# A change to a kernel

A Trainium2 kernel in raw Bass. Each change is traced through the code before it is run; then its result is given, and at the end why.

## The inputs

From the reference program:

~~~python
D_MODEL = 1024
BATCH = 1
SEQ = 1024
DEPTH = 1
DEC_BATCH = 8
DEC_SEQ = 1
PAST_LEN = 8192
PAGE_SIZE = 128
GDN_HEAD_DIM = 128
GDN_WIDTH = D_MODEL // 2
GDN_HEADS = GDN_WIDTH // GDN_HEAD_DIM
GDN_CHUNK = 64
CONV_WIDTH = 4
S5_CH_PER_GROUP = 16
S5_WIDTH = D_MODEL - GDN_WIDTH
S5_GROUPS = S5_WIDTH // S5_CH_PER_GROUP
S5_STATE = 64
MIX_WIDTH = GDN_WIDTH + S5_WIDTH
QKV_WIDTH = 3 * GDN_WIDTH
IN_COLS = QKV_WIDTH + GDN_WIDTH + 2 * GDN_HEADS + S5_WIDTH
N_EXPERTS = 16
N_EXPERT_GROUPS = 4
EXPERTS_PER_GROUP = N_EXPERTS // N_EXPERT_GROUPS
TOP_K = 2
D_EXPERT = 256
NORM_EPS = 1e-6
kernel_name = 'hymba_gdn_s5_grouped_moe_step'
~~~

The reference program's inputs, by name, type and shape:

~~~text
x_prompt: float32 [1, 1024, 1024]
x_sample: float32 [8, 1, 1024]
c_prompt: float32 [1, 1024]
c_sample: float32 [8, 1024]
state_conv: float32 [1, 8, 3, 1536]
state_gdn: float32 [1, 8, 4, 128, 128]
state_s5_re: float32 [1, 8, 32, 64]
state_s5_im: float32 [1, 8, 32, 64]
norm1_g: float32 [1, 1024]
norm2_g: float32 [1, 1024]
w_ada: float32 [1, 1024, 6144]
b_ada: float32 [1, 6144]
w_in: float32 [1, 1024, 2568]
conv_w: float32 [1, 4, 1536]
a_log: float32 [1, 4]
dt_bias: float32 [1, 4]
gdn_norm_g: float32 [1, 128]
s5_lambda_re: float32 [1, 32, 64]
s5_lambda_im: float32 [1, 32, 64]
s5_log_dt: float32 [1, 32]
s5_b_re: float32 [1, 32, 64, 16]
s5_b_im: float32 [1, 32, 64, 16]
s5_c_re: float32 [1, 32, 16, 64]
s5_c_im: float32 [1, 32, 16, 64]
s5_d: float32 [1, 512]
s5_glu_w: float32 [1, 512, 512]
s5_glu_b: float32 [1, 512]
s5_norm_g: float32 [1, 512]
w_out: float32 [1, 1024, 1024]
w_router: float32 [1024, 16]
b_router: float32 [16]
w_gate: float32 [1, 16, 1024, 256]
w_up: float32 [1, 16, 1024, 256]
w_down: float32 [1, 16, 256, 1024]
final_g: float32 [1024]
~~~

## The kernel

This version passes the check below. Parts that the changes do not touch are left out, as marked.

~~~python
from contextlib import ExitStack
import concourse.bass as bass
from concourse import mybir
ALU = mybir.AluOpType
ACT = mybir.ActivationFunctionType
AX = mybir.AxisListType
F32 = mybir.dt.float32
I32 = mybir.dt.int32
U32 = mybir.dt.uint32
P = 128
D = 1024
KD = D // P
SEQ = 1024
NT = SEQ // P
DEC = 8
T = SEQ + DEC
HEADS = 4
GW = 512
QKV = 3 * GW
MQ = QKV // P
CW = 4
GROUPS = 32
CH = 16
# ... lines 24 to 28 left out
EPS = 1e-6
SEG = T // 3
PI2 = 6.283185307179586
class Steps:
    def __init__(self, sem, at):
        self.sem, self.at, self.n = sem, at, 0
    def did(self, ins, name=None):
        ins.then_inc(self.sem, 1)
        self.n += 1
        if name is not None:
            self.at[name] = self.n
    def wait(self, eng, name):
        eng.wait_ge(self.sem, self.at.get(name, 1))
    def drain(self, eng):
        if self.n:
            eng.wait_ge(self.sem, self.n)
def emit(nc, A, O, marks):
    ctx = ExitStack()
    def sem(name):
        return ctx.enter_context(nc.semaphore(name))
    def steps(name):
        return Steps(sem(name), marks.setdefault(name, {}))
    def dram(name, shape, dt=F32):
        return nc.dram_tensor(name, shape, dt, kind="Internal").ap()
    with ctx:
        sb = lambda name, shape, dt=F32: ctx.enter_context(nc.sbuf_tensor(name, shape, dt))
        ps = [ctx.enter_context(nc.psum_tensor(f"bank{i}", [P, 512], F32)) for i in range(8)]
        ident = sb("ident", [P, P])
        vecT = sb("vecT", [P, 117])
        modT = sb("modT", [P, 48, 9])
        hT = sb("hT", [P, KD, T])
        tail = sb("tail", [P, MQ, 3 + DEC])
        small = sb("small", [P, 64])
        cT = sb("cT", [P, KD, 9])
        B_ADA, N1G, N2G, CONVW, GNG, SNG = 0, 48, 56, 64, 112, 113
        def bc(ap, shape, axis=2):
            return ap.unsqueeze(axis).to_broadcast(shape)
        def room(flat):
            at = [0]
            def part(rows, *shape):
                size = 1
                for n in shape:
                    size *= n
                v = flat[0:rows, at[0]:at[0] + size]
                at[0] += size
                assert at[0] <= flat.shape[1]
                if len(shape) == 2:
                    v = v.rearrange("p (a b) -> p a b", b=shape[1])
                elif len(shape) == 3:
# ... lines 78 to 238 stand in the diff
        Vd = msb("Vd", [DEC, GW])
        NG = 8
        small_room = msb("small_room", [P, 3648])
        s5_room = room(small_room[:, :])
        D16 = s5_room(CH, GROUPS)
        Bb, B2 = s5_room(P, GROUPS, CH), s5_room(P, GROUPS, CH)
        Q1, Q2 = s5_room(P, 4, P), s5_room(P, 4, P)
        X0 = s5_room(P, GROUPS, DEC)
        J = s5_room(P, P)
        LC = s5_room(P, 2, GROUPS, LAGS + 1)
        LB = s5_room(P, 2, GROUPS, LAGS)
        rho, ph = s5_room(P, GROUPS), s5_room(P, 2, GROUPS)
        s5 = {n: A["s5_" + n][0] for n in ("lambda_re", "lambda_im", "log_dt", "b_re", "b_im", "c_re", "c_im", "d")}
# ... lines 252 to 260 stand in the diff
        big_up = msb("big_up", [P, P])
        bd = msb("bd", [P, 4, P])
        pick = msb("pick", [P, 8, 8])
        s2 = ctx.enter_context(ExitStack())
        w_ring = s2.enter_context(nc.sbuf_tensor("w_ring", [P, 2, KD, 512], F32))
        w_gates = s2.enter_context(nc.sbuf_tensor("w_gates", [P, KD, 8], F32))
        pre = s2.enter_context(nc.sbuf_tensor("pre", [P, 2, 3 + T], F32))
        convd = s2.enter_context(nc.sbuf_tensor("convd", [P, MQ, 3, DEC], F32))
        crows = s2.enter_context(nc.sbuf_tensor("crows", [3 * DEC, QKV], F32))
# ... lines 270 to 275 left out
        crow1, crow2 = scratch(P, 4, P), scratch(P, 4, P)
        x0row = scratch(P, 2, P)
        w4 = scratch(P, 12, GROUPS)
        gate_rows = scratch(8, T)
        s5_land, s5_x0, s5_c = sem("s5_land"), sem("s5_x0"), sem("s5_c")
        w_in_v = A["w_in"][0].rearrange("(k p) n -> p k n", p=P)
# ... lines 282 to 299 stand in the diff
                sp.dma_start(dtl[:, :], s5["log_dt"].unsqueeze(0).to_broadcast([P, GROUPS])).then_inc(s5_land, 16)
                sp.dma_start(drow[:, :], s5["d"].rearrange("(g c) -> g c", c=CH)).then_inc(s5_land, 16)
                b_re, b_im = (s5[n].rearrange("g p c -> p g c") for n in ("b_re", "b_im"))
                for dst, src in ((B1[0:ST], b_re), (B1[ST:P], b_im), (B2[0:ST], b_im), (B2[ST:P], b_re)):
                    sp.dma_start(dst, src).then_inc(s5_land, 16)
                c_re, c_im = (s5[n].rearrange("(q g) c p -> (g c) q p", q=4) for n in ("c_re", "c_im"))
                for dst, src in ((crow1[:, :, 0:ST], c_re), (crow1[:, :, ST:P], c_im), (crow2[:, :, 0:ST], c_im), (crow2[:, :, ST:P], c_re)):
                    sp.dma_start(dst, src).then_inc(s5_c, 16)
                for n, name in enumerate(("state_s5_re", "state_s5_im")):
                    sp.dma_start(x0row[:, :, n * ST:(n + 1) * ST], A[name][0].rearrange("(x b) g p -> (b g) x p", x=2)).then_inc(s5_x0, 16)
                dve.wait(sp, "newrows")
                sp.dma_start(O["conv_p"][0, 0], newrows[0:3, :]).then_inc(conv_out, 16)
                sp.dma_start(O["conv_s"][0, :, 2, :], newrows[3:11, :]).then_inc(conv_out, 16)
                sp.dma_start(O["conv_s"][0, :, 0:2, :], A["state_conv"][0, :, 1:3, :]).then_inc(conv_out, 16)
# ... lines 314 to 338 stand in the diff
                t.wait_ge(gate_land, 16)
                act.wait(t, f"pre{MQ - 2}")
                for x in range(3):
                    for k in range(KD):
                        mm = t.matmul(ps[x][0:8, 0:SEG], w_gates[:, k, :], hT[:, k, x * SEG:(x + 1) * SEG], start=(k == 0), stop=(k == KD - 1))
                pe.did(mm, "gate_rows")
                act.wait(t, f"pre{MQ - 1}")
                dve.wait(t, "conv_state")
# ... lines 347 to 355 left out
                for step in range(2):
                    q = 3 + step
                    t.wait_ge(w_land[q % 2], 16 * (q // 2 + 1))
                    for i in range(9):
# ... lines 360 to 373 left out
                        if b == 1:
                            dve.wait(t, "crow")
# ... lines 376 to 384 left out
                dve.wait(t, "gates")
                act.wait(t, "Q")
                for m in range(MQ):
                    dst = ps[4 + m // 4]
                    mm = t.transpose(dst[0:11, (m % 4) * P:(m % 4 + 1) * P], tail[:, m, :], ident[:, :])
# ... lines 390 to 397 stand in the diff
                        dve.wait(a, f"conv{m - 2}")
                    else:
                        pool.wait(a, "pad")
                    for s in range(3):
                        act.did(a.activation(pre[:, m % 2, 3 + s * SEG:3 + (s + 1) * SEG],
                                             ps[3 * (m % 2) + s][:, 0:SEG], ACT.Copy), f"pre{m}")
                    if m >= 1:
                        dve.wait(a, f"conv{m - 1}")
                        act.did(a.activation(qkvT[:, m - 1, :], qkvT[:, m - 1, :], ACT.Silu))
                dve.wait(a, f"conv{MQ - 1}")
# ... lines 408 to 410 left out
                for b in range(18):
# ... lines 412 to 418 left out
                    elif b == 3:
# ... lines 420 to 423 left out
                        act.did(a.activation(X0[:, :, :].rearrange("p g (x b) -> p x b g", x=2),
                                             ps[4][:, 0:256].rearrange("p (x b g) -> p x b g", x=2, b=4), ACT.Copy), "X0")
                    i, n = b % 9, P if b % 9 < NT else DEC
                    pe.wait(a, f"zu{b}")
                    if b < 9:
                        act.did(a.activation(Z[0:n, i, :], ps[b % 4][0:n, :], ACT.Silu), f"zu{b}")
                    elif i < NT:
                        act.did(a.activation(V[:, :, i, :], ps[b % 4][:, :].rearrange("p (g c) -> p g c", c=CH), ACT.Copy), f"zu{b}")
                    else:
# ... lines 433 to 441 stand in the diff
                pool.drain(g)
                pool.did(g.affine_select(out=J[:, :], in_=J[:, :], compare_op=ALU.not_equal, fill=-1.0, base=-ST,
                                         pattern=[[-1, P]], channel_multiplier=1))
                pool.drain(g)
                pool.did(g.affine_select(out=J[:, :], in_=J[:, :], compare_op=ALU.not_equal, fill=1.0, base=ST,
                                         pattern=[[-1, P]], channel_multiplier=1), "clear")
                pool.did(g.memset(pick[:, :, :], 0.0))
                pool.drain(g)
                pool.did(g.affine_select(out=pick[:, :, :], in_=pick[:, :, :], compare_op=ALU.not_equal, fill=1.0,
                                         base=0, pattern=[[1, 8], [-1, 8]], channel_multiplier=0))
# ... lines 452 to 456 left out
                pool.did(g.affine_select(out=upper[:, :], in_=upper[:, :], compare_op=ALU.is_ge, fill=0.0,
                                         base=0, pattern=[[1, P]], channel_multiplier=-1))
                pool.did(g.affine_select(out=neg_lo[:, :], in_=neg_lo[:, :], compare_op=ALU.is_ge, fill=-BIG,
                                         base=0, pattern=[[1, P]], channel_multiplier=-1))
                pool.did(g.affine_select(out=big_up[:, :], in_=big_up[:, :], compare_op=ALU.is_ge, fill=0.0,
                                         base=0, pattern=[[1, P]], channel_multiplier=-1))
                for j, b in enumerate((16, 32, 64)):
                    blocks = bd[:, j, :].rearrange("p (n b) -> p n b", b=b)
                    pool.drain(g)
                    pool.did(g.affine_select(out=blocks, in_=blocks, compare_op=ALU.is_ge, fill=0.0,
                                             base=0, pattern=[[-b, P // b], [0, b]], channel_multiplier=1))
                    pool.drain(g)
                    pool.did(g.affine_select(out=blocks, in_=blocks, compare_op=ALU.is_ge, fill=0.0,
                                             base=b - 1, pattern=[[b, P // b], [0, b]], channel_multiplier=-1))
                for j in (3, 2, 1):
                    pool.drain(g)
# ... lines 473 to 478 stand in the diff
                dve.drain(v)
                for m in range(MQ):
                    act.wait(v, f"pre{m}")
                    w = [vecT[:, CONVW + i * MQ + m:CONVW + i * MQ + m + 1] for i in range(CW)]
                    y, yd = qkvT[:, m, 0:SEQ], qkvT[:, m, SEQ:T]
                    dve.did(v.tensor_copy(tail[:, m, :], pre[:, m % 2, SEQ:3 + T]))
                    dve.did(v.tensor_scalar(yd, convd[:, m, 0, :], w[0], None, ALU.mult))
                    dve.did(v.tensor_scalar(y, pre[:, m % 2, 0:SEQ], w[0], None, ALU.mult))
# ... lines 487 to 506 left out
                dve.did(v.tensor_scalar(crow2[:, :, :], crow2[:, :, :], -1.0, None, ALU.mult), "crow")
# ... lines 508 to 569 left out
                pool.wait(v, "pad")
# ... lines 571 to 595 left out
        Y, vb, kTn, at, qg, kd = (hT[:, :, :].rearrange("p k t -> p (k t)")[:, n * 1024:(n + 1) * 1024]
# ... lines 597 to 599 left out
        S = t3("S", [P, HEADS, P])
        zland = sem("zland")
# ... lines 602 to 604 left out
        hp_land, s_out = sem("hp_land"), sem("gdn_out")
        pe, act, dve, pool = steps("s3_pe"), steps("s3_act"), steps("s3_dve"), steps("s3_pool")
        def chunk(m, c):
            return qkvT[:, m, c * P:(c + 1) * P]
        with nc.Block() as block:
            @block.sync
            def _(sp):
                sp.dma_start(hp[:, 0, :], A["dt_bias"][0:1, :].to_broadcast([P, HEADS])).then_inc(hp_land, 16)
                sp.dma_start(hp[:, 1, :], A["a_log"][0:1, :].to_broadcast([P, HEADS])).then_inc(hp_land, 16)
                pool.wait(sp, "zeros")
                for n in range(SLOTS // 2 + 2):
                    sp.dma_start(xs_d[n * 2 * P:(n + 1) * 2 * P, :].rearrange("(a p) d -> p a d", p=P),
                                 Og[:, 4:8, :].rearrange("p i n -> p (i n)").rearrange("p (a d) -> p a d", a=2)).then_inc(zland, 16)
                dve.wait(sp, "S7_1")
                sp.dma_start(O["gdn_p"][0, 0].rearrange("h k v -> k h v"), S[:, :, :]).then_inc(s_out, 16)
                sp.wait_ge(s_out, 16)
            @block.gpsimd
            def _(g):
# ... lines 623 to 626 left out
                for c in range(NT):
                    b = c % 2
                    for l in range(2):
# ... lines 630 to 636 left out
                        act.wait(g, f"D{c}_{l}")
# ... lines 638 to 641 left out
                    for k in range(1, 4):
                        for l in range(2):
                            if k > 1:
                                pe.wait(g, f"Z{k - 1}_{c}_{l}")
# ... lines 646 to 649 left out
            def _(t):
                for m in range(2 * HEADS):
                    (dve if m % 2 else act).wait(t, f"sq{m}")
# ... lines 653 to 664 left out
                def scan_step(c, l, step):
                    b = c % 2
                    bank = ps[6 + l]
                    for hh in range(2):
                        h = 2 * l + hh
                        lo, hi = bank[:, hh * P:(hh + 1) * P], bank[:, 256 + hh * P:256 + (hh + 1) * P]
# ... lines 671 to 691 left out
                for c in range(NT):
# ... lines 693 to 760 left out
                    for k in range(1, 4):
# ... lines 762 to 768 left out
                        for l in range(2):
                            act.wait(t, f"Z{k}_{c}_{l}")
                            if k == 1:
                                act.wait(t, f"X{c}_{l}")
# ... lines 773 to 784 left out
            def _(a):
# ... lines 786 to 810 left out
                def flat(x):
                    return x.rearrange("p h n -> p (h n)")
                for c in range(NT):
# ... lines 814 to 838 left out
                    for l in range(2):
                        pe.wait(a, f"X{c}_{l}")
                        act.did(a.activation(flat(Xi[:, l]), ps[3 * l + 1][:, 0:256], ACT.Copy), f"X{c}_{l}")
                    for k in range(1, 4):
                        for l in range(2):
                            pe.wait(a, f"Z{k}_{c}_{l}")
# ... lines 845 to 847 left out
            def _(v):
# ... lines 849 to 860 left out
                pe.wait(v, f"ss{2 * HEADS - 1}")
# ... lines 862 to 876 left out
                def scan_r(c):
                    if c >= 0:
                        for l in range(2):
                            pe.wait(v, f"ks{c}_{l}")
# ... lines 881 to 896 left out
                for c in range(NT):
# ... lines 898 to 911 left out
                    for l in range(2):
                        pe.wait(v, f"kk{c}_{l}")
                        act.wait(v, f"D{c}_{l}")
# ... lines 915 to 943 left out
        s_in_land = sem("gdn_state_in")
# ... lines 945 to 957 left out
        with nc.Block() as block:
            @block.sync
            def _(sp):
                for b in range(DEC):
                    sp.dma_start(Sd[:, b], A["state_gdn"][0, b].rearrange("h k v -> k h v")).then_inc(s_in_land, 16)
                for b in range(DEC):
                    dve.wait(sp, f"S{b}")
                    sp.dma_start(O["gdn_s"][0, b].rearrange("h k v -> k h v"), Sd[:, b]).then_inc(s_out, 16)
                sp.wait_ge(s_out, 16 * (1 + DEC))
            @block.gpsimd
            def _(g):
                pool.did(g.memset(d8, 1.0))
                pool.did(g.memset(ones8, 1.0))
                pool.drain(g)
                pool.did(g.affine_select(out=d8, in_=d8, compare_op=ALU.is_equal, fill=0.0, base=0,
                                         pattern=[[1, DEC], [-1, DEC]], channel_multiplier=0))
                pool.drain(g)
                for h in range(HEADS):
                    for col, m in ((kcol, HEADS + h), (qcol, h)):
                        pool.did(g.tensor_tensor(col[:, h], bc(qkvT[:, m, SEQ:T], [P, DEC, DEC]), d8, ALU.mult), "cols")
            @block.scalar
            def _(a):
                act.did(a.activation(ad, gg[0:DEC, NT, :], ACT.Exp), "ad")
                dve.wait(a, "ssq")
                act.did(a.activation(sp_t[:, 0, 0:NT], sp_t[:, 0, 0:NT], ACT.Sqrt), "rms")
                for i in range(9):
                    n = P if i < NT else DEC
                    if i == NT:
                        dve.wait(a, "ssq8")
                        act.did(a.activation(sp_t[0:DEC, 0, NT], sp_t[0:DEC, 0, NT], ACT.Sqrt), "rms8")
                    pe.wait(a, f"oT{i}")
                    act.did(a.activation(hT[:, 0:HEADS, i * P:i * P + n], ps[i % 4][:, :].rearrange("p (h n) -> p h n", h=HEADS)[:, :, 0:n],
                                         ACT.Copy, scale=vecT[:, GNG:GNG + 1]), f"oT{i}")
# ... lines 991 to 1032 left out
            def _(v):
# ... lines 1034 to 1037 left out
                def squares(tiles, n, name):
                    x = Og[0:n, tiles, :].rearrange("p i (h n) -> p i h n", h=HEADS)
                    y = sqv.rearrange("p i (h n) -> p i h n", h=HEADS) if n == P else sqd[0:n].unsqueeze(1)
                    ms = sp_t[0:n, 0, tiles, :]
# ... lines 1042 to 1061 left out
                pe.wait(v, "rows")
# ... lines 1063 to 1078 left out
                for b in range(DEC):
# ... lines 1080 to 1083 left out
                    if b == 0:
                        act.wait(v, "rms")
# ... lines 1086 to 1124 left out
        ada_col_land = [sem("ada_col_land0"), sem("ada_col_land1")]
        ada_row = z2[0:9, :, :].rearrange("p g n -> p (g n)")
        def load_ada(sp, c):
            sp.dma_start(ada_col[c % 2][:, :, :], w_ada[:, :, (4 + c) * 512:(5 + c) * 512]).then_inc(ada_col_land[c % 2], 16)
# ... lines 1129 to 1131 left out
        tt_land, s5_out = sem("tt_land"), sem("s5_out")
        pe, act, dve, pool = steps("s4_pe"), steps("s4_act"), steps("s4_dve"), steps("s4_pool")
        with nc.Block() as block:
# ... lines 1135 to 1156 left out
            def _(g):
# ... lines 1158 to 1180 left out
                for q in range(4):
                    gs, Es = slice(q * NG, (q + 1) * NG), Es2[:, q % 2]
                    for bnk in range(2):
                        dve.wait(g, f"rot{q}_{bnk}")
                        part = slice(4 * bnk, 4 * bnk + 4)
# ... lines 1186 to 1194 left out
            def _(t):
                pool.wait(t, "clear")
                for q in range(4):
# ... lines 1198 to 1233 left out
                    lo, hi = q * NG, (q + 1) * NG
# ... lines 1235 to 1276 left out
            def _(a):
                for q in range(4):
# ... lines 1279 to 1281 left out
                    for bnk in range(2):
                        src = ps[bnk][:, :].rearrange("p (g n) -> p g n", g=4)
                        part = slice(4 * bnk, 4 * bnk + 4)
# ... lines 1285 to 1312 left out
            def _(v):
# ... lines 1314 to 1319 left out
                def tables(q):
                    gs = slice(q * NG, (q + 1) * NG)
                    CL, CS, Ec, Es = CL2[:, q % 2], CS2[:, q % 2], Ec2[:, q % 2], Es2[:, q % 2]
                    def table(dst, tmp, lam, x, y, n, op, name, first=0):
                        shape = [P, NG, n, CH]
# ... lines 1325 to 1354 left out
                for q in range(4):
# ... lines 1356 to 1367 left out
                    for bnk in range(2):
                        part = slice(4 * bnk, 4 * bnk + 4)
                        src, turned = (ps[x + bnk][:, :].rearrange("p (g n) -> p g n", g=4) for x in (0, 2))
# ... lines 1371 to 1407 left out
            def _(sp):
                sp.dma_start(glu_w[:, :, :], A["s5_glu_w"][0].rearrange("(k p) n -> p k n", p=P)).then_inc(g_land, 16)
                sp.dma_start(glu_b[:, :], A["s5_glu_b"][0:1, :].to_broadcast([P, GW])).then_inc(g_land, 16)
                sp.dma_start(w_out[:, :, :], A["w_out"][0].rearrange("(k p) n -> p k n", p=P)).then_inc(land6, 16)
                sp.dma_start(X2[:, 0:NT, :], A["x_prompt"][0].rearrange("(i p) d -> p i d", p=P)).then_inc(land6, 16)
                sp.dma_start(X2[0:DEC, NT, :], A["x_sample"].rearrange("b o d -> (b o) d")).then_inc(land6, 16)
                sp.dma_start(w_r[:, :, :], A["w_router"].rearrange("(k p) e -> p k e", p=P)).then_inc(rland, 16)
                sp.dma_start(b_r[:, :], A["b_router"].unsqueeze(0).to_broadcast([P, EXPERTS])).then_inc(rland, 16)
# ... lines 1416 to 1474 left out
                dve.did(v.tensor_scalar(small[:, 10:19], small[:, 0:9], 1.0 / GW, EPS, ALU.mult, ALU.add), "ms")
# ... lines 1476 to 1525 left out
            def _(sp):
                pe.wait(sp, "mix8_1")
                for e in range(2):
                    load_gate_up(sp, e, e)
                    load_down(sp, e, e)
# ... lines 1531 to 1779 left out
        t7 = lambda name, shape: s7.enter_context(nc.sbuf_tensor(name, shape, F32))
        xin = [t7(f"xin{p}", [P, D]) for p in range(2)]
        xT = [t7(f"xT{p}", [P, KD, P]) for p in range(2)]
# ... lines 1783 to 1792 left out
        def pairs(eng, body, tail=None):
# ... lines 1794 to 1802 left out
            def _(sp):
                with sp.Fori(1, EXPERTS // 2) as it:
                    for b in range(2):
                        done = sp.value_load(exp_t[0:1, bass.ds(it * 2 + (b - 1), 1)], min_val=1, max_val=SLOTS)
                        sp.wait_ge(gu_ps, done)
                        load_gate_up(sp, it * 2 + b, b)
                        sp.wait_ge(dn_ps, done)
                        load_down(sp, it * 2 + b, b)
            @block.gpsimd
            def _(g):
                def load(s, p):
                    g.dma_start(xin[p][:, :], xs_v[bass.ds(s, 1)].rearrange("o p d -> p (o d)")).then_inc(x_in[p], 16)
                def body(it):
                    if isinstance(it, int):
                        load(1, 1)
                    else:
                        g.wait_ge(xT_ps, it * 2)
                        load(it * 2 + 1, 1)
                    g.wait_ge(xT_ps, it * 2 + 1)
                    load(it * 2 + 2, 0)
                load(0, 0)
                pairs(g, body)
# ... lines 1825 to 1944 left out
            def _(sp):
                sp.dma_start(fg[:, :], A["final_g"].unsqueeze(0).to_broadcast([P, D])).then_inc(fland, 16)
                for i in range(9):
                    dve.wait(sp, f"yn{i}")
                    if i < NT:
                        sp.dma_start(O["y_p"][0, i * P:(i + 1) * P, :], yn[:, i % 2, :]).then_inc(y_fin[i % 2], 16)
                    else:
                        sp.dma_start(O["y_s"][:, 0, :], yn[0:DEC, i % 2, :]).then_inc(y_fin[i % 2], 16)
                sp.wait_ge(y_fin[0], 16 * 5)
                sp.wait_ge(y_fin[1], 16 * 4)
            @block.gpsimd
            def _(g):
                for i in range(9):
                    n = P if i < NT else DEC
                    if i >= 3:
                        dve.wait(g, f"c{i - 3}")
                        act.wait(g, f"c0_{i - 3}")
                    for j in range(2):
                        g.indirect_dma_start(ya[0:n, i % 3, j, :], None, ys_d, bass.IndirectOffsetOnAxis(ap=pos[0:n, i, j:j + 1], axis=0)).then_inc(ygot[i % 3], 16)
            @block.tensor
            def _(t):
                for half_ in range(2):
                    for k in range(4):
                        mm = t.matmul(ps[half_][:, k * P:(k + 1) * P], modT[:, GT2 + 4 * half_ + k, 0:1].to_broadcast([P, P]), ident[:, :], start=True, stop=True)
                        mm = t.matmul(ps[2 + half_][0:DEC, k * P:(k + 1) * P], modT[:, GT2 + 4 * half_ + k, 1:9], ident[:, :], start=True, stop=True)
                pe.did(mm, "gt2")
# ... lines 1971 to 1977 left out
                def scaled(i):
                    n = P if i < NT else DEC
                    a.wait_ge(ygot[i % 3], 32 * (i // 3 + 1))
                    if i >= 2:
                        dve.wait(a, f"x{i - 2}")
                    act.did(a.activation(sq8[0:n, i % 2, :], ya[0:n, i % 3, 0, :], ACT.Copy, scale=combine[0:n, i, 0:1]), f"c0_{i}")
# ... lines 1984 to 2042 left out
    for _ in range(2):
        nc = new_core()
        A = {n: nc.dram_tensor("in_" + n, shape, F32, kind="ExternalInput").ap() for n, shape in shapes}
# ... lines 2046 to 2057 left out
~~~

## The check

Each version is built for the chip and then run in the instruction-level simulator with its race detector on. The run must end, and the outputs must be finite and agree with the reference within bounds. A version can fail by a data race, a semaphore race, a deadlock, NaN or inf, wrong values, a read of memory that it has not written, or a refusal by the build. The simulator fills memory that was never written with NaN and refuses most reads of bytes that still belong to an earlier tile.

## Change 1, to the kernel above

~~~diff
--- before.py
+++ after.py
@@ -78,161 +78,6 @@
                     v = v.rearrange("p (a b c) -> p a b c", b=shape[1], c=shape[2])
                 return v
             return part
-        front = ctx.enter_context(ExitStack())
-        fsb = lambda name, shape, dt=F32: front.enter_context(nc.sbuf_tensor(name, shape, dt))
-        loads1, x_land = sem("loads1"), sem("x_land")
-        ada_land = [sem(f"ada_land{q}") for q in range(4)]
-        pe, act, dve, pool = steps("s1_pe"), steps("s1_act"), steps("s1_dve"), steps("s1_pool")
-        ada_in = fsb("ada_in", [P, 4, KD, 512])
-        X = fsb("X", [P, 9, D])
-        crow = fsb("crow", [9, D])
-        vrow = fsb("vrow", [117, P])
-        sq = fsb("sq", [P, D])
-        A1 = fsb("A1", [P, KD, 9])
-        ada_row = fsb("ada_row", [9, 4, 512])
-        w_ada = A["w_ada"][0].rearrange("(k p) n -> p k n", p=P)
-        rows = [(A["b_ada"][0], 48), (A["norm1_g"][0], 8), (A["norm2_g"][0], 8),
-                (A["conv_w"][0].rearrange("i n -> (i n)"), 48), (A["gdn_norm_g"][0], 1),
-                (A["s5_norm_g"][0], 4)]
-        def load_rows(eng, some, at):
-            for v, n in some:
-                eng.dma_start(vrow[at:at + n, :], v.rearrange("(m p) -> m p", p=P)).then_inc(loads1, 16)
-                at += n
-        with nc.Block() as block:
-            @block.sync
-            def _(sp):
-                sp.dma_start(crow[0:1, :], A["c_prompt"]).then_inc(loads1, 16)
-                sp.dma_start(crow[1:9, :], A["c_sample"]).then_inc(loads1, 16)
-                load_rows(sp, rows[0:2], 0)
-            @block.gpsimd
-            def _(g):
-                pool.did(g.memset(ident[:, :], 0.0))
-                pool.drain(g)
-                pool.did(g.affine_select(out=ident[:, :], in_=ident[:, :], compare_op=ALU.not_equal, fill=1.0,
-                                         base=0, pattern=[[-1, P]], channel_multiplier=1), "ident")
-            @block.scalar
-            def _(a):
-                load_rows(a, rows[2:6], B_ADA + N2G)
-                for q in (0, 2):
-                    a.dma_start(ada_in[:, q], w_ada[:, :, q * 512:(q + 1) * 512]).then_inc(ada_land[q], 16)
-                a.dma_start(X[:, 0:NT, :], A["x_prompt"][0].rearrange("(i p) d -> p i d", p=P)).then_inc(x_land, 16)
-                a.dma_start(X[0:DEC, NT, :], A["x_sample"].rearrange("b o d -> (b o) d")).then_inc(x_land, 16)
-                for q in (1, 3):
-                    a.dma_start(ada_in[:, q], w_ada[:, :, q * 512:(q + 1) * 512]).then_inc(ada_land[q], 16)
-                a.wait_ge(loads1, 16 * 8)
-                act.did(a.activation(crow[:, :], crow[:, :], ACT.Silu), "silu_c")
-                a.wait_ge(x_land, 32)
-                dve.wait(a, "clear_ss")
-                for i in range(9):
-                    n = P if i < NT else DEC
-                    act.drain(a)
-                    act.did(a.activation(sq[0:n, :], X[0:n, i, :], ACT.Square, accum_out=small[0:n, i:i + 1]), "ss")
-                dve.wait(a, "ms")
-                act.did(a.activation(small[:, 10:19], small[:, 10:19], ACT.Sqrt), "rms")
-                dve.wait(a, "A1_0")
-                for i in range(NT):
-                    pe.wait(a, f"xT0_{i}")
-                    for k in range(4):
-                        act.did(a.activation(hT[:, k, i * P:(i + 1) * P], ps[i % 3][:, k * P:(k + 1) * P],
-                                             ACT.Identity, scale=A1[:, k, 0:1], bias=modT[:, k, 0:1]), f"hT0_{i}")
-                dve.wait(a, "A1_1")
-                for i in range(0, NT, 2):
-                    pe.wait(a, f"xT1_{i}")
-                    for k in range(4, KD):
-                        act.did(a.activation(hT[:, k, i * P:(i + 1) * P], ps[i % 3 + 3][:, (k - 4) * P:(k - 3) * P],
-                                             ACT.Identity, scale=A1[:, k, 0:1], bias=modT[:, k, 0:1]), f"hT1_{i}")
-            @block.tensor
-            def _(t):
-                pool.wait(t, "ident")
-                t.wait_ge(loads1, 16 * 8)
-                act.wait(t, "silu_c")
-                for k in range(KD):
-                    mm = t.transpose(ps[7][:, k * 9:k * 9 + 9], crow[:, k * P:(k + 1) * P], ident[0:9, 0:9])
-                mm = t.transpose(ps[7][:, 128:128 + 117], vrow[:, :], ident[0:117, 0:117])
-                pe.did(mm, "vec")
-                dve.wait(t, "cT")
-                def ada(q):
-                    t.wait_ge(ada_land[q], 16)
-                    for k in range(KD):
-                        mm = t.matmul(ps[(6, 5, 7, 4)[q]][0:9, :], cT[:, k, :], ada_in[:, q, k, :], start=(k == 0), stop=(k == KD - 1))
-                    pe.did(mm, f"ada{q}")
-                def ada_transposes(half_):
-                    dve.wait(t, f"ada_row{2 + half_}")
-                    for n in range(2):
-                        for m in range(4):
-                            mm = t.transpose(ps[6 + half_][:, 36 * n + 9 * m:36 * n + 9 * m + 9], ada_row[:, half_ + 2 * n, m * P:(m + 1) * P], ident[0:9, 0:9])
-                    pe.did(mm, f"adaT{half_}")
-                def x_transpose(half_, i):
-                    n, b = P if i < NT else DEC, i % 3 + 3 * half_
-                    dve.wait(t, f"xs{i}")
-                    if i >= 3:
-                        (dve if half_ and (i - 3) % 2 else act).wait(t, f"hT{half_}_{i - 3}")
-                    for k in range(4):
-                        mm = t.transpose(ps[b][:, k * P:k * P + n], X[0:n, i, (4 * half_ + k) * P:(4 * half_ + k + 1) * P], ident[0:n, 0:n])
-                    pe.did(mm, f"xT{half_}_{i}")
-                dve.wait(t, "vecT")
-                ada(0)
-                ada(2)
-                ada_transposes(0)
-                ada(1)
-                for i in range(9):
-                    x_transpose(0, i)
-                ada(3)
-                ada_transposes(1)
-                for i in range(9):
-                    x_transpose(1, i)
-            @block.vector
-            def _(v):
-                dve.did(v.memset(small[:, :], 1.0), "clear_ss")
-                pe.wait(v, "vec")
-                dve.did(v.tensor_copy(cT[:, :, :].rearrange("p k n -> p (k n)"), ps[7][:, 0:72]), "cT")
-                dve.did(v.tensor_copy(vecT[:, :], ps[7][:, 128:128 + 117]), "vecT")
-                def rows_copy(q):
-                    pe.wait(v, f"ada{q}")
-                    dve.did(v.tensor_copy(ada_row[:, q, :], ps[(6, 5, 7, 4)[q]][0:9, :]), f"ada_row{q}")
-                def modulation(half_):
-                    pe.wait(v, f"adaT{half_}")
-                    for n in range(2):
-                        m0 = 8 * n + 4 * half_
-                        dve.did(v.tensor_tensor(modT[:, m0:m0 + 4, :], ps[6 + half_][:, 36 * n:36 * n + 36].rearrange("p (m n) -> p m n", m=4),
-                                                bc(vecT[:, B_ADA + m0:B_ADA + m0 + 4], [P, 4, 9]), ALU.add))
-                    dve.drain(v)
-                    ks = slice(4 * half_, 4 * half_ + 4)
-                    dve.did(v.tensor_scalar(A1[:, ks, :], modT[:, 8 + 4 * half_:12 + 4 * half_, :], 1.0, None, ALU.add))
-                    dve.drain(v)
-                    dve.did(v.tensor_tensor(A1[:, ks, :], A1[:, ks, :], bc(vecT[:, N1G + 4 * half_:N1G + 4 * half_ + 4], [P, 4, 9]), ALU.mult), f"A1_{half_}")
-                    dve.drain(v)
-                rows_copy(0)
-                rows_copy(2)
-                modulation(0)
-                act.wait(v, "ss")
-                dve.did(v.tensor_scalar(small[:, 10:19], small[:, 0:9], 1.0 / D, EPS, ALU.mult, ALU.add), "ms")
-                act.wait(v, "rms")
-                dve.did(v.reciprocal(small[:, 20:29], small[:, 10:19]))
-                dve.drain(v)
-                for i in range(9):
-                    n = P if i < NT else DEC
-                    dve.did(v.tensor_scalar(X[0:n, i, :], X[0:n, i, :], small[0:n, 20 + i:21 + i], None, ALU.mult), f"xs{i}")
-                for half_ in range(2):
-                    ks = slice(4 * half_, 4 * half_ + 4)
-                    if half_ == 1:
-                        rows_copy(1)
-                        rows_copy(3)
-                        modulation(1)
-                    for i in range(9):
-                        if i < NT and (half_ == 0 or i % 2 == 0):
-                            continue
-                        pe.wait(v, f"xT{half_}_{i}")
-                        if i < NT:
-                            for k in range(4, KD):
-                                dve.did(v.tensor_scalar(hT[:, k, i * P:(i + 1) * P], ps[i % 3 + 3][:, (k - 4) * P:(k - 3) * P],
-                                                        A1[:, k, 0:1], modT[:, k, 0:1], ALU.mult, ALU.add), f"hT1_{i}")
-                        else:
-                            src = ps[i % 3 + 3 * half_][:, :].rearrange("p (k n) -> p k n", k=4)[:, :, 0:DEC]
-                            dve.did(v.tensor_tensor(hT[:, ks, SEQ:T], src, A1[:, ks, 1:9], ALU.mult))
-                            dve.drain(v)
-                            dve.did(v.tensor_tensor(hT[:, ks, SEQ:T], hT[:, ks, SEQ:T], modT[:, ks, 1:9], ALU.add))
-        front.close()
         mid = ctx.enter_context(ExitStack())
         msb = lambda name, shape, dt=F32: mid.enter_context(nc.sbuf_tensor(name, shape, dt))
         V = msb("V", [P, GROUPS, LAGS, CH])
@@ -252,9 +97,10 @@
         ROUND = 12582912.0
         mid2 = ctx.enter_context(ExitStack())
         msb = lambda name, shape, dt=F32: mid2.enter_context(nc.sbuf_tensor(name, shape, dt))
-        Z = msb("Z", [P, 9, GW])
+        ZO = msb("ZO", [P, 18, GW])
+        Z, Og = ZO[:, 0:9, :], ZO[:, 9:18, :]
+        X = ZO[:, :, :].rearrange("p i n -> p (i n)").rearrange("p (i d) -> p i d", d=D)
         gates = msb("gates", [P, 9, 8])
-        Og = msb("Og", [P, 9, GW])
         qkvT = msb("qkvT", [P, MQ, T])
         upper = msb("upper", [P, P])
         neg_lo = msb("neg_lo", [P, P])
@@ -282,18 +128,52 @@
         BIG = 1e30
         w_cols = [0, 512, 1024, QKV, QKV + GW + 8]
         w_land, w_first = [sem("w_in_a"), sem("w_in_b")], sem("w_first")
+        cland, vland = sem("c_land"), sem("vec_land")
+        x_land = [sem(f"x_land{n}") for n in range(4)]
+        ada_land = [[sem(f"ada_land{h}_{n}") for n in range(4)] for h in range(2)]
+        XG = ((0, 1), (2, 3), (4, 5), (6, 7, 8))
+        early = room(w_ring[:, 1].rearrange("p k n -> p (k n)"))
+        crow, sq, vrow = early(9, D), early(P, D), early(117, P)
+        ada_row, cP = early(P, 2, 512), early(P, KD, 32)
+        A1 = Q1.rearrange("p q n -> p (q n)")[:, 0:72].rearrange("p (k n) -> p k n", k=KD)
+        pickq = Q2.rearrange("p q n -> p (q n)")[:, 0:18].rearrange("p (n b) -> p n b", n=2)
+        qflat = qkvT[:, :, :].rearrange("p m t -> p (m t)")
+        vflat = V[:, :, :, :].rearrange("p g j c -> p (g j c)")
+        w_ada = A["w_ada"][0].rearrange("(k p) n -> p k n", p=P)
+        def ada_in(h, k):
+            flat, at = (qflat, k) if h == 0 else (vflat, k) if k < 4 else (qflat, k + 4)
+            return flat[:, at * D:(at + 1) * D].rearrange("p (n c) -> p n c", n=2)
+        rows = [(A["b_ada"][0], 48), (A["norm1_g"][0], 8), (A["norm2_g"][0], 8),
+                (A["conv_w"][0].rearrange("i n -> (i n)"), 48), (A["gdn_norm_g"][0], 1),
+                (A["s5_norm_g"][0], 4)]
         gate_land, conv_land, conv_out = sem("gate_land"), sem("conv_land"), sem("conv_out")
         pe, act, dve, pool = steps("s2_pe"), steps("s2_act"), steps("s2_dve"), steps("s2_pool")
         with nc.Block() as block:
             @block.sync
             def _(sp):
+                def load_ada(h):
+                    for k in range(KD):
+                        src = w_ada[:, k, 0:2 * D].rearrange("p (n h c) -> p h n c", n=2, h=2)[:, h]
+                        sp.dma_start(ada_in(h, k), src).then_inc(ada_land[h][k // 2], 16)
+                sp.dma_start(crow[0:1, :], A["c_prompt"]).then_inc(cland, 16)
+                sp.dma_start(crow[1:9, :], A["c_sample"]).then_inc(cland, 16)
+                for n, tiles in enumerate(XG):
+                    for i in tiles:
+                        if i < NT:
+                            sp.dma_start(X[:, i, :], A["x_prompt"][0, i * P:(i + 1) * P, :]).then_inc(x_land[n], 16)
+                        else:
+                            sp.dma_start(X[0:DEC, NT, :], A["x_sample"].rearrange("b o d -> (b o) d")).then_inc(x_land[n], 16)
+                load_ada(0)
+                sp.dma_start(w_ring[:, 0, :, 0:256], w_in_v[:, :, 0:256]).then_inc(w_first, 16)
+                load_ada(1)
+                sp.dma_start(crows[:, :], A["state_conv"][0].rearrange("b i n -> (b i) n")).then_inc(conv_land, 16)
+                sp.dma_start(w_ring[:, 0, :, 256:512], w_in_v[:, :, 256:512]).then_inc(w_land[0], 16)
                 with nc.allow_non_contiguous_dma(reason="eight gate columns"):
                     sp.dma_start(w_gates[:, :, :], w_in_v[:, :, QKV + GW:QKV + GW + 8]).then_inc(gate_land, 16)
-                sp.dma_start(crows[:, :], A["state_conv"][0].rearrange("b i n -> (b i) n")).then_inc(conv_land, 16)
                 for q in range(1, 5):
-                    if q >= 2:
-                        pe.wait(sp, f"chunk{q - 2}")
+                    pe.wait(sp, f"chunk{q - 2}" if q >= 2 else "adaT1")
                     sp.dma_start(w_ring[:, q % 2], w_in_v[:, :, w_cols[q]:w_cols[q] + 512]).then_inc(w_land[q % 2], 16)
+                dve.wait(sp, "hT1")
                 for n, name in enumerate(("lambda_re", "lambda_im")):
                     for rep in range(2):
                         sp.dma_start(lamrow[:, n, rep * ST:(rep + 1) * ST], s5[name]).then_inc(s5_land, 16)
@@ -314,25 +194,92 @@
                 sp.wait_ge(conv_out, 48)
             @block.tensor
             def _(t):
+                pool.wait(t, "ident")
+                t.wait_ge(cland, 32)
+                act.wait(t, "silu_c")
+                for k in range(KD):
+                    mm = t.transpose(ps[7][:, k * 9:k * 9 + 9], crow[:, k * P:(k + 1) * P], ident[0:9, 0:9])
+                t.wait_ge(vland, 16 * 6)
+                mm = t.transpose(ps[7][:, 128:128 + 117], vrow[:, :], ident[0:117, 0:117])
+                pe.did(mm, "vec")
+                for i in range(9):
+                    n = P if i < NT else DEC
+                    dve.wait(t, f"xs{i}")
+                    for half_ in range(2):
+                        b = 3 * half_ + i % 3
+                        if i >= 3:
+                            (dve if half_ else act).wait(t, f"ev{half_}_{i - 3}")
+                        for k in range(4):
+                            mm = t.transpose(ps[b][:, k * P:k * P + n], X[0:n, i, (4 * half_ + k) * P:(4 * half_ + k + 1) * P], ident[0:n, 0:n])
+                        pe.did(mm, f"xT{half_}_{i}")
+                def ada(h):
+                    if h == 0:
+                        pool.wait(t, "cT0")
+                        dve.wait(t, "cT")
+                    else:
+                        dve.wait(t, "ada_row0")
+                    for k in range(KD):
+                        if k % 2 == 0:
+                            t.wait_ge(ada_land[h][k // 2], 32)
+                        for n in range(2):
+                            j = 32 * (2 * n + k % 2)
+                            mm = t.matmul(ps[6][j:j + 32, :], cP[:, k, :], ada_in(h, k)[:, n, :], start=(k < 2), stop=(k >= KD - 2))
+                    pe.did(mm, f"ada{h}")
+                def ada_turn(h):
+                    if h == 0:
+                        dve.wait(t, "vecT")
+                        pool.wait(t, "pickq")
+                    else:
+                        dve.wait(t, "A1_0")
+                    dve.wait(t, f"ada_row{h}")
+                    for m in range(4):
+                        mm = t.matmul(ps[7][:, 384 + 18 * m:402 + 18 * m], ada_row[:, h, m * P:(m + 1) * P], pickq.rearrange("p n b -> p (n b)"), start=True, stop=True)
+                    pe.did(mm, f"adaT{h}")
                 def conv_state():
                     t.wait_ge(conv_land, 16)
                     for x in range(MQ):
                         mm = t.transpose(ps[7][:, x * 24:x * 24 + 24], crows[:, x * P:(x + 1) * P], ident[0:24, 0:24])
                     pe.did(mm, "conv_state")
-                for m in range(MQ):
+                def qkv(m, s, ks):
                     q = m // 4
-                    if m % 4 == 0:
-                        t.wait_ge(w_first if q == 0 else w_land[q % 2], 16 * (q // 2 + 1))
-                    if m == 1:
+                    for k in ks:
+                        mm = t.matmul(ps[3 * (m % 2) + s][:, 0:SEG], w_ring[:, q % 2, k, (m % 4) * P:(m % 4 + 1) * P],
+                                      hT[:, k, s * SEG:(s + 1) * SEG], start=(k == 0), stop=(k == KD - 1))
+                    return mm
+                def modulated(h):
+                    dve.wait(t, f"hT{h}")
+                    act.wait(t, f"hT{h}")
+                lo, hi = range(4), range(4, KD)
+                ada(0)
+                ada_turn(0)
+                t.wait_ge(w_first, 16)
+                for half_ in range(2):
+                    (dve if half_ else act).wait(t, f"ev{half_}_8")
+                modulated(0)
+                for s in range(3):
+                    qkv(0, s, lo)
+                qkv(1, 0, lo)
+                ada(1)
+                qkv(1, 1, lo)
+                ada_turn(1)
+                qkv(1, 2, lo)
+                modulated(1)
+                for m in range(2):
+                    for s in range(3):
+                        mm = qkv(m, s, hi)
+                    pe.did(mm, f"qkv{m}")
+                    if m == 0:
+                        dve.wait(t, "A1_1")
                         conv_state()
+                for m in range(2, MQ):
+                    q = m // 4
                     if m == 2:
                         t.wait_ge(w_land[0], 16)
-                    if m >= 2:
-                        act.wait(t, f"pre{m - 2}")
+                    elif m % 4 == 0:
+                        t.wait_ge(w_land[q % 2], 16 * (q // 2 + 1))
+                    act.wait(t, f"pre{m - 2}")
                     for s in range(3):
-                        for k in range(KD):
-                            mm = t.matmul(ps[3 * (m % 2) + s][:, 0:SEG], w_ring[:, q % 2, k, (m % 4) * P:(m % 4 + 1) * P],
-                                          hT[:, k, s * SEG:(s + 1) * SEG], start=(k == 0), stop=(k == KD - 1))
+                        mm = qkv(m, s, range(KD))
                     pe.did(mm, f"qkv{m}")
                     if m % 4 == 3:
                         pe.at[f"chunk{q}"] = pe.n
@@ -390,8 +337,43 @@
                 pe.did(mm, "newrows")
             @block.scalar
             def _(a):
-                for x, landed in enumerate((w_first, w_land[0])):
-                    a.dma_start(w_ring[:, 0, :, x * 256:(x + 1) * 256], w_in_v[:, :, x * 256:(x + 1) * 256]).then_inc(landed, 16)
+                at = 0
+                for v, n in rows:
+                    a.dma_start(vrow[at:at + n, :], v.rearrange("(m p) -> m p", p=P)).then_inc(vland, 16)
+                    at += n
+                a.wait_ge(cland, 32)
+                act.did(a.activation(crow[:, :], crow[:, :], ACT.Silu), "silu_c")
+                dve.wait(a, "clear_ss")
+                def squares(i):
+                    n = P if i < NT else DEC
+                    a.wait_ge(x_land[min(i // 2, 3)], 32 if i < 6 else 48)
+                    act.drain(a)
+                    act.did(a.activation(sq[0:n, :], X[0:n, i, :], ACT.Square, accum_out=small[0:n, i:i + 1]), f"ss{i}")
+                def root(part, name):
+                    dve.wait(a, "ms" + name)
+                    act.did(a.activation(small[:, part], small[:, part], ACT.Sqrt), "rms" + name)
+                def evict(i):
+                    n = P if i < NT else DEC
+                    pe.wait(a, f"xT0_{i}")
+                    act.did(a.activation(hT[:, 0:4, i * P:i * P + n], ps[i % 3][:, :].rearrange("p (k n) -> p k n", k=4)[:, :, 0:n], ACT.Copy), f"ev0_{i}")
+                for i in range(4):
+                    squares(i)
+                root(slice(10, 14), "0")
+                for i in range(4, 9):
+                    squares(i)
+                    if i < 8:
+                        evict(i - 4)
+                root(slice(14, 19), "1")
+                for i in range(4, 9):
+                    evict(i)
+                for h in range(2):
+                    dve.wait(a, f"A1_{h}")
+                    if h == 0:
+                        act.drain(a)
+                    else:
+                        dve.wait(a, "ev1_8")
+                    for k in (4 * h + 1, 4 * h + 3):
+                        act.did(a.activation(hT[:, k, 0:SEQ], hT[:, k, 0:SEQ], ACT.Identity, scale=A1[:, k, 0:1], bias=modT[:, k, 0:1]), f"hT{h}")
                 for m in range(MQ):
                     pe.wait(a, f"qkv{m}")
                     if m >= 2:
@@ -433,9 +415,18 @@
                         act.did(a.activation(Vd[:, :], ps[b % 4][0:n, :], ACT.Copy), f"zu{b}")
             @block.gpsimd
             def _(g):
-                pool.did(g.memset(Z[:, NT, :], 0.0))
+                pool.did(g.memset(ident[:, :], 0.0))
+                pool.did(g.memset(cP, 0.0), "cT0")
+                pool.drain(g)
+                pool.did(g.affine_select(out=ident[:, :], in_=ident[:, :], compare_op=ALU.not_equal, fill=1.0,
+                                         base=0, pattern=[[-1, P]], channel_multiplier=1), "ident")
+                pool.drain(g)
+                for n in range(2):
+                    pool.did(g.tensor_tensor(pickq[:, n], ident[:, 64 * n:64 * n + 9], ident[:, 64 * n + 32:64 * n + 41], ALU.add), "pickq")
                 pool.did(g.memset(gates[:, NT, :], 0.0))
-                pool.did(g.memset(pre[:, :, 0:3], 0.0), "pad")
+                pool.did(g.memset(pre[:, :, 0:3], 0.0))
+                pe.wait(g, "xT1_8")
+                pool.did(g.memset(Z[:, NT, :], 0.0), "pad")
                 pool.did(g.memset(J[:, :], 0.0))
                 pool.did(g.memset(LC[:, 0, :, 0:1], 1.0))
                 pool.did(g.memset(LC[:, 1, :, 0:1], 0.0))
@@ -473,6 +464,60 @@
                     pool.did(g.tensor_tensor(bd[:, j, :], bd[:, j, :], bd[:, j - 1, :], ALU.subtract))
             @block.vector
             def _(v):
+                dve.did(v.memset(small[:, :], 1.0), "clear_ss")
+                pe.wait(v, "vec")
+                pool.wait(v, "cT0")
+                turned = ps[7][:, 0:72].rearrange("p (k n) -> p k n", k=KD)
+                dve.did(v.tensor_copy(cP[:, :, 0:9], turned), "cT")
+                dve.did(v.tensor_copy(cT[:, :, :], turned))
+                dve.did(v.tensor_copy(vecT[:, :], ps[7][:, 128:128 + 117]), "vecT")
+                def inverse_rms(lo, hi, name):
+                    act.wait(v, f"ss{hi - 1}")
+                    dve.did(v.tensor_scalar(small[:, 10 + lo:10 + hi], small[:, lo:hi], 1.0 / D, EPS, ALU.mult, ALU.add), "ms" + name)
+                    act.wait(v, "rms" + name)
+                    dve.did(v.reciprocal(small[:, 20 + lo:20 + hi], small[:, 10 + lo:10 + hi]))
+                    dve.drain(v)
+                def scaled(i):
+                    n = P if i < NT else DEC
+                    dve.did(v.tensor_scalar(X[0:n, i, :], X[0:n, i, :], small[0:n, 20 + i:21 + i], None, ALU.mult), f"xs{i}")
+                def evict(i):
+                    n = P if i < NT else DEC
+                    pe.wait(v, f"xT1_{i}")
+                    dve.did(v.tensor_copy(hT[:, 4:KD, i * P:i * P + n], ps[3 + i % 3][:, :].rearrange("p (k n) -> p k n", k=4)[:, :, 0:n]), f"ev1_{i}")
+                inverse_rms(0, 4, "0")
+                for i in range(4):
+                    scaled(i)
+                for i in range(4):
+                    evict(i)
+                inverse_rms(4, 9, "1")
+                scaled(4)
+                scaled(5)
+                for i in range(4, 9):
+                    if i + 2 < 9:
+                        scaled(i + 2)
+                    evict(i)
+                def modulation(h):
+                    pe.wait(v, f"ada{h}")
+                    dve.did(v.tensor_copy(ada_row[:, h, :], ps[6][:, :]), f"ada_row{h}")
+                    pe.wait(v, f"adaT{h}")
+                    turned = ps[7][:, 384:456].rearrange("p (m n b) -> p n m b", m=4, n=2)
+                    ks = slice(4 * h, 4 * h + 4)
+                    for n in range(2):
+                        m0 = 8 * n + 4 * h
+                        dve.did(v.tensor_tensor(modT[:, m0:m0 + 4, :], turned[:, n], bc(vecT[:, B_ADA + m0:B_ADA + m0 + 4], [P, 4, 9]), ALU.add))
+                    dve.drain(v)
+                    dve.did(v.scalar_tensor_tensor(out=A1[:, ks, :], in0=modT[:, 8 + 4 * h:12 + 4 * h, :], scalar=1.0,
+                                                   in1=bc(vecT[:, N1G + 4 * h:N1G + 4 * h + 4], [P, 4, 9]), op0=ALU.add, op1=ALU.mult), f"A1_{h}")
+                    dve.drain(v)
+                    if h == 0:
+                        act.wait(v, "ev0_8")
+                    for k in (4 * h, 4 * h + 2):
+                        dve.did(v.tensor_scalar(hT[:, k, 0:SEQ], hT[:, k, 0:SEQ], A1[:, k, 0:1], modT[:, k, 0:1], ALU.mult, ALU.add))
+                    dve.did(v.tensor_tensor(hT[:, ks, SEQ:T], hT[:, ks, SEQ:T], A1[:, ks, 1:9], ALU.mult))
+                    dve.drain(v)
+                    dve.did(v.tensor_tensor(hT[:, ks, SEQ:T], hT[:, ks, SEQ:T], modT[:, ks, 1:9], ALU.add), f"hT{h}")
+                modulation(0)
+                modulation(1)
                 pe.wait(v, "conv_state")
                 dve.did(v.tensor_copy(convd[:, :, :, :].rearrange("p m i b -> p m b i"),
                                       ps[7][:, 0:24 * MQ].rearrange("p (m b i) -> p m b i", m=MQ, i=3)), "conv_state")
~~~

### Trace

1. Hunks in order.
- Hunk 1 removes the `front` block, its buffers, its semaphores and its block end.
- Hunk 2 merges `Z` and `Og` into `ZO` [P,18,512]; `X` views it as [P,9,1024].
- Hunk 3 adds `cland`, `vland`, `x_land[4]`, `ada_land[2][4]`. It puts `crow, sq, vrow, ada_row, cP` in `w_ring[:, 1]`, `A1` in `Q1`, `pickq` in `Q2`, `ada_in` in `qkvT` and `V`, and reorders the SP DMAs.
- Hunk 4, PE: transposes into banks 0–5 and 7, `ada` into bank 6, `ada_turn` into bank 7 columns 384–455, split qkv groups.
- Hunk 5, ACT: `vrow` loads, squares, roots, evictions, modulation of odd k.
- Hunk 6, Pool: `ident`, `cP`, `pickq`, the `Z` memset behind `xT1_8`.
- Hunk 7, DVE: copies, rms, evictions, `modulation`.

2. Space and views. `early` takes 1024+1024+128+1024+256 = 3456 of 4096 columns. `ada_in` in `qflat` reaches (7+4+1)·1024 = 12288, below 12·1032 = 12384. h=0 uses slots 0–7; h=1 uses `vflat` 0–3 and `qflat` 8–11, so the halves are disjoint. `vflat` needs 32·LAGS·16 ≥ 4096; LAGS is left out, but `V[:, :, i, :]` for i up to 7 gives at least 8. `ZO` equals `Z` plus `Og` in size.

3. DMA counts. `cland` gets 2 DMAs, waited at 32. `vland` gets 6, waited at 96. `x_land` gets 2, 2, 2, 3, waited at 32 for i<6 and 48 after. Each `ada_land[h][n]` gets k=2n and 2n+1, waited at 32. All are full totals. `w_land[0]`: first DMA waited at 16 at m=2; the q=2 load follows `chunk0` (after m=3) and is waited at 32 at m=8. `w_land[1]`: 16 at m=4, q=3 after `chunk1`. No count can be met by a later DMA.

4. Can the x transposes deadlock? DVE runs `evict(3)` before `inverse_rms(4, 9)`. `xT1_3` needs `xs3`, `ev0_0` and `ev1_0`. ACT issues `evict(0)` after `squares(4)`, needing only `xT0_0`. ACT's `evict(3)`, after `squares(7)`, needs `xT0_3`, which needs only `xs3` and `ev0_0`. `squares(8)` then releases `ms1`, `rms1`, `xs4`, `xs5`. PE i=4 needs `ev0_1`, `ev1_1`, already issued. PE i=8 needs `xs8` (DVE trip i=6) and `ev1_5` (trip 5). The chain runs through.

5. `small` and `X`. Does `scaled(i)` overwrite `X[i]` before its square? `act.wait(v, "ss3")` and `"ss8"` precede each group. Rows 8–127 of column 8 hold the 1.0 from `clear_ss`, so root and reciprocal stay finite. `ms0` writes columns 10–13 while ACT accumulates into 4–8, disjoint. `reciprocal` is followed by `dve.drain`.

6. Bank 7. DVE reads columns 0–71 twice and 128–244, the last marked `vecT`. PE's next write is `ada_turn(0)` behind `dve.wait(t, "vecT")`. `ada_turn(1)` waits `A1_0`, issued after the reads of `turned`. `conv_state()` waits `A1_1`. Each `ada_turn` matmul has start=True into its own 18 columns and nothing accumulates, so clearing the bank's bits leaves earlier data intact.

7. Bank 6 groups. j = 32·(2n + k%2). k=0 gives j=0, 64 with start; k=1 gives 32, 96 with start; k=2 adds on 0, 64; k=7 stops on 32, 96. The Trainium skill, "PSUM — Partial Sum Buffer", states that a first matmul clears bits only over the quadrants it writes, so the four groups are independent. The skill's page "TensorE: Matmul & The Clock Gate" gives output starts 0, 32, 64 and 96 as column tiles; all four share row position 0. `cP` columns 9–31 are zeroed (`cT0`), and DVE's copy waits `cT0`, so all 128 rows are written and finite. `ada(1)` waits `ada_row0` before reusing the bank.

8. Values. `(n h c)` gives column n·1024 + h·512 + c: n=0 shift, n=1 scale. `pickq[p, n, b]` is 1 at p = 64n+b and 64n+32+b, summing the even-k and odd-k partials. Output m lands at 384+18m as (n b), read as `(m n b)`, stored at `m0 = 8n + 4h`, as the old code did. `A1 = (modT + 1)·norm1_g` matches. DVE modulates k = 4h, 4h+2 and the decode columns, ACT k = 4h+1, 4h+3 over 0:SEQ; every element is covered once.

9. `hT` order. h=0: DVE waits `ev0_8`, ACT drains. h=1: ACT waits `ev1_8`; DVE has drained its own evictions. PE's `modulated(h)` waits both marks, and the ACT mark holds its last k.

10. Split qkv groups. Banks 0–5 were read by evictions; PE waits `ev0_8` and `ev1_8` first. `lo` opens each bank with start at k=0; between `lo` and `hi` only banks 6 and 7 receive start matmuls. m=0, 1 use weight columns 0–255, covered by `w_first`.

11. Reuse of `w_ring[:, 1]`. The q=1 load waits `adaT1`. `crow`, `vrow`, `cP`, `ada_row` are read by PE at or before it. `ada_row` was written by DVE before `ada_row1`. ACT's last `sq` write is `ss8`, ordered by `ss8` → `xs8` → PE → `adaT1`. That order is a real semaphore chain.

12. Reuse of `qkvT`, `V`, `X`. The DVE conv writes `qkvT` after `pre0`, hence after `qkv0`, which follows `ada(1)`. ACT writes `V` and `Z` after `zu{b}`, later PE marks. `Z[:, 8]` is flat 4096–4607, inside `X[4]`; the memset waits `xT1_8`. ACT waits `pad` at m=0; `xT1_8` does not depend on it. Under its own name, `Og` is next written in a later block; the backing of `scratch` is left out.

13. Reuse of `Q1`, `Q2`. ACT's `Q` writes come after its own reads of `A1` and after `pe.wait(a, "qkv…")`, which follow `modulated(1)` and `adaT1`. Those writing lines are left out.

14. Why `dve.wait(sp, "hT1")`? It holds the s5 scratch loads until the modulation ends; the backing of `scratch` is left out (lines 270–275). `hT1` depends on `ada_land[1]` and `w_first`, issued before SP's first wait, and SP reaches it after `chunk2`, so no cycle forms. The q=4 load waits `chunk2`, which needs q=2, issued earlier.

15. The removed block end. `ident` is now ordered by `pool.wait(t, "ident")`; Pool drains before `pickq`. `vecT` for the DVE conv follows several drains. The Pool mask code runs earlier than before but touches only its own buffers in the printed lines. `cT` is read in a later block.

16. Weighing. No fault follows from the printed lines. The riskiest new access is the q=1 load over `sq`, `cP` and `ada_row`, closed by `pe.wait(sp, ... "adaT1")` through the chain of step 11; next are the four interleaved groups in bank 6, closed by `start=(k < 2)` on separate quadrants. The forecast is a pass.

Verdict before the run: it passes the check (chance of passing: 72 in 100).

### Result

The version passed the check. It also gave the right result on a Trainium2 chip.

## Why change 1 passed

A near version failed with a data race:

~~~text
PsumBankConflict: PSUM bank conflict (core 0): DVE READ(bank7) and the earlier PE WRITE(bank7) both use PSUM bank 7, partitions 0-31, and nothing orders them: the earlier instruction is PE instruction #155 and engine DVE is only synchronized with PE instructions through #141.
Prior Instruction I-316 :  PE Matmult out=[dt.float32@bank7_set+216:[[512, 128], [1, 24]]] in=[dt.float32@ident_set:[[128, 24], [1, 24]], dt.float32@crows_set+1152:[[1536, 24], [1, 128]]] start_tensor_calc=True stop_tensor_calc=True is_transpose=True tile_size=(32, 128) tile_position=(0, 0) 
[cut]
~~~

From that version to this one:

~~~diff
--- before.py
+++ after.py
@@ -264,5 +264,4 @@
                 ada_turn(1)
                 qkv(1, 2, lo)
-                conv_state()
                 modulated(1)
                 for m in range(2):
@@ -270,4 +269,7 @@
                         mm = qkv(m, s, hi)
                     pe.did(mm, f"qkv{m}")
+                    if m == 0:
+                        dve.wait(t, "A1_1")
+                        conv_state()
                 for m in range(2, MQ):
                     q = m // 4
~~~

Bank 7 has three PE writers in the printed lines of this block: the `vec` transposes, `ada_turn`, and `conv_state()`. The last one could most easily have broken. It writes columns 0–287 (12 × 24). DVE reads `turned = ps[7][:, 384:456]` in `modulation(1)`, so the columns are disjoint.

The Trainium skill, "PSUM — Partial Sum Buffer", states that two engines on one bank and quadrant at once collide even at different addresses. The message applies the same rule.

In the near version, `conv_state()` followed `qkv(1, 2, lo)` with only `t.wait_ge(conv_land, 16)` in front. DVE had waited only for `adaT1` before reading. I-316 is the x = 9 transpose: 9·24 = 216 in bank 7, 9·128 = 1152 in `crows`. The DVE read is cut from the message. Counting the block's PE instructions in order, #141 is the last matmul of `ada_turn(1)`, marked `adaT1`, and I-316 is 4 + 10 = 14 later, at #155. The bank 7 reads ordered only through `adaT1` are the two `turned[:, n]` reads of `modulation(1)`.

The passing version puts `dve.wait(t, "A1_1")` before `conv_state()`. `A1_1` is incremented after a `dve.drain(v)` that follows both reads. In the kernel before the change, those reads lay in the `front` block, an earlier block than `conv_state()`. The near version on a chip: not run.

The trace in hindsight. Step 6 decided it with "`conv_state()` waits `A1_1`", the very line the near version lacks. It did not say that the hazard is by bank and holds despite disjoint columns. Step 16 named the q=1 load and bank 6 as riskiest, leaving out bank 7.

Step 5 has one false detail: `ms0` does not run while ACT accumulates into columns 4–8, because `root(slice(10, 14), "0")` waits `ms0` before `squares(4)`. The two are ordered, so the step's conclusion stands.

Step 2 inferred LAGS ≥ 8 from a use of `V`. Steps 13 and 14 rested on left-out lines: the `Q` writes and the backing of `scratch`. The pass with the race detector on settles these for the simulator. The chip run gave the right result with the four quadrant groups of step 7, including the output starting at partition 96.

To carry over. When merging blocks or moving a PE write earlier makes several results share one PSUM bank, check that each PE write is ordered against every DVE or ACT read of that bank and quadrant, for example by a wait on a mark that follows the last such read. Disjoint columns do not remove the need for that order.
